# A change to a kernel

A Trainium2 kernel in raw Bass. Each change is traced through the code before it is run; then its result is given, and at the end why.

## The inputs

From the reference program:

~~~python
D_MODEL = 1024
BATCH = 1
SEQ = 256
DEPTH = 2
HEAD_DIM = 64
NSA_HEADS = 8
NSA_GROUPS = 2
NSA_HPG = NSA_HEADS // NSA_GROUPS
CMP_LEN = 32
CMP_STRIDE = 16
CMP_HIDDEN = 256
SEL_BLK = 64
N_SEL = 16
WINDOW = 512
DSA_HEADS = 8
DSA_KV_RANK = 128
IDX_HEADS = 8
IDX_DIM = 64
DSA_TOPK = 256
DIFF_HEADS = 8
DIFF_DIM = 64
D_FF = 4 * D_MODEL
NUM_BUCKETS = 32
MAX_DISTANCE = 128
REL_HEADS = NSA_HEADS + DSA_HEADS
QBLK = 128
N_EVEN = (DEPTH + 1) // 2
N_ODD = DEPTH // 2
ALPHA = (2 * DEPTH) ** 0.25
BETA = (8 * DEPTH) ** -0.25
NEG_INF = -1e30
BIG = 1e9
EPS = 1e-5
NSA_Q = NSA_HEADS * HEAD_DIM
NSA_KV = 2 * NSA_GROUPS * HEAD_DIM
NSA_GATE = NSA_HEADS * 3
DSA_Q = DSA_HEADS * HEAD_DIM
EVEN_SIZES = (NSA_Q, NSA_KV, NSA_KV, NSA_KV, NSA_GATE, DSA_Q, DSA_KV_RANK, IDX_HEADS * IDX_DIM, IDX_DIM, IDX_HEADS)
EVEN_IN = sum(EVEN_SIZES)
EVEN_OUT = NSA_Q + DSA_HEADS * HEAD_DIM
ODD_IN = 3 * DIFF_HEADS * 2 * DIFF_DIM
ODD_OUT = DIFF_HEADS * 2 * DIFF_DIM
DEPTH_2 = 1
CONV_W = 5
def setup_inputs(seed=0):
    out = dict(first_inputs(seed))
    for name, value in second_inputs(seed + 1).items():
        if name != "x":
            out[name + "_2"] = value
    return out
def setup_inputs(seed=0):
    import zlib
    import numpy as np
    out = dict(_drawn_inputs(seed))
    spreads = {}
    factors = {'nsa_pe_k': 19.988,
     'dsa_kv_norm': 8.0,
     'diff_subln': 8.0,
     'dn_out_norm_2': 11.687,
     'q_norm_2': 27.356,
     'k_norm_2': 27.284,
     'norm_mix_post_2': 3.6,
     'norm_mlp_pre_2': 13.642,
     'norm_mlp_post_2': 51.804}
    for name, (base, spread) in spreads.items():
        noise = np.random.default_rng([zlib.crc32(name.encode()), seed]).standard_normal(out[name].shape)
        drawn = base * np.exp(spread * noise) if base else spread * noise
        out[name] = __import__('jax').numpy.asarray(drawn.astype(out[name].dtype))
    for name, factor in factors.items():
        out[name] = (out[name] * factor).astype(out[name].dtype)
    return out
~~~

## The kernel

This version passes the check below. Parts that the changes do not touch are left out, as marked.

~~~python
import math
from contextlib import ExitStack
from functools import partial
import numpy as np
import concourse.bass as bass
from concourse import mybir
F32 = mybir.dt.float32
F32R = mybir.dt.float32r
ALU = mybir.AluOpType
ACT = mybir.ActivationFunctionType
AX_X = mybir.AxisListType.X
ROOTS = "natural_log_exp_and_others"
# ... lines 13 to 57 left out
    at = np.where(dist >= 0, t5_bucket(dist), NUM_BUCKETS)
# ... lines 59 to 113 left out
    def at(self, *name):
        return self.told.get(name, (None, 1)) if self.counting else self.told[name]
# ... lines 116 to 127 left out
    def at(self, name, times=1):
        return self.sems.get(name), 16 * times
# ... lines 130 to 158 left out
        self.at, self.top = 0, 0
# ... lines 160 to 213 left out
        at, n = at_n
        w = w[:, at * n:at * n + n, :]
    return np.ascontiguousarray(w).reshape(P, -1)
def program(nc, I, out):
    ctx = ExitStack()
    with ctx:
        mem = Memory(nc)
        pe, act, vec, pool = (Signal(nc, ctx, n) for n in ("tensor", "scalar", "vector", "gpsimd"))
# ... lines 222 to 320 left out
        after = late_at + (6 + 2 * LEVELS) * P
# ... lines 322 to 1307 left out
        def feature_high(e, by, tag, t, i, dst, halves_, at, rows=P):
# ... lines 1309 to 1311 left out
        def feature_low(e, tag, t, i, dst, halves_, at, rows=P):
# ... lines 1313 to 1691 left out
        mem.at = after_cols
# ... lines 1693 to 1709 left out
        mem.at = two_at
# ... lines 1711 to 1727 left out
        mem.at = phase_base + 4640
# ... lines 1729 to 1735 left out
        o_acc = mem.take("o_acc", QT, 512)
# ... lines 1737 to 1742 left out
        mem.at = after_cols
# ... lines 1744 to 2044 left out
        def by_half(b, rows, n, at=0, groups=4):
# ... lines 2046 to 2052 left out
        before = {(0, 0): (0, 2), (0, 1): (0, 0), (1, 1): (1, 2), (1, 0): (1, 1)}
        def delta_tensor(e, d, t, first):
# ... lines 2055 to 2147 left out
            if real:
                b = ps.take(e, ("o", k), vec, "o_acc", k)
# ... lines 2150 to 2226 left out
        def delta_vector(e, d, t, first):
# ... lines 2228 to 2230 left out
            n_levels = LEVELS if real else 4
            gc, e_tot, e_gc, e_last, bg = (st[:, i, :] for i in range(5))
            beta = ba[0:C, t, 4 * d:4 * d + 4]
            parts, near, far, xs, ws = halves_of(k, B, C, real, back)
            N = HALF if real else C
            level = lambda l, back_, r: wide(half_masks[r, JOIN * back_ + l, 0:N])
            e.wait_ge(*act.at("e_tot_in", k))
            e.tensor_tensor(e_tot[0:C], e_tot[0:C], gc[0:C], ALU.subtract).then_inc(*vec.up("e_tot", k))
            e.wait_ge(*act.at("e_gc", k))
            e.tensor_tensor(bg[0:C], e_gc[0:C], beta, ALU.mult).then_inc(*vec.up("bg", k))
            yield
            Rv = ps.of(("R", k))[:, :].rearrange("p (h c) -> p h c", h=4)
            e.wait_ge(*pe.at("R", k))
            for h in range(4):
                e.scalar_tensor_tensor(B["a"][0:C, h, 0:C], Rv[0:C, h, 0:C], gc[0:C, h:h + 1], masks[0:C, 2 + back, 0:C],
                                       ALU.subtract, ALU.max).then_inc(*vec.up())
                if real:
                    e.scalar_tensor_tensor(B["qk"][0:C, h, 0:C], Rv[0:C, h, 0:C], gc[0:C, h:h + 1], masks[0:C, 4 + back, 0:C],
                                           ALU.subtract, ALU.min).then_inc(*vec.up())
            vec.also("R", k)
            yield
            K = ps.of(("K", k))
            e.wait_ge(*act.at("a", k))
            e.wait_ge(*pe.at("K", k))
            for h in range(4):
                e.scalar_tensor_tensor(B["a"][0:C, h, 0:C], K[0:C, h * P:h * P + C], beta[:, h:h + 1], B["a"][0:C, h, 0:C],
                                       ALU.mult, ALU.mult).then_inc(*vec.up())
            vec.also("a", k)
            yield
            e.wait_ge(*vec.at("a", k))
            for r in parts:
                e.tensor_tensor(xs[r, 0:4, :], B["a"][r, :, r], level(0, 1 - back, r), ALU.mult).then_inc(*vec.up())
            if real:
                e.memset(B["xT"][far, :, near], 0.0).then_inc(*vec.up())
            if k == (0, 2):
                lower_weights(e, OUT2 + 1)
            e.wait_ge(*act.at("aT", k))
            for r in parts:
                e.tensor_tensor(xs[r, 4:8, :], B["aT"][r, :, r], level(0, back, r), ALU.mult).then_inc(*vec.up())
            vec.also("x0", k)
            e.wait_ge(*vec.at("x0", k))
            e.tensor_tensor(xs, half_masks[0:C, 2 * JOIN, 0:N].unsqueeze(1).broadcast_to([C, 8, N]), xs, ALU.subtract).then_inc(
                *vec.up("x", k, 0))
            vec.also("xT", k, 0)
            yield
            for l in range(1, n_levels):
                b = ps.of(("w", k, l))
                e.wait_ge(*pe.at("w", k, l))
                if l == JOIN:
                    e.tensor_copy(ws[far], by_half(b, far, N)).then_inc(*vec.up("w", k, l))
                else:
                    e.tensor_tensor(ws, by_half(b, slice(0, C), N), level(l, 1 - back, slice(0, C)), ALU.mult).then_inc(*vec.up("w", k, l))
                if l == 3 and real:
                    e.tensor_tensor(B["qdec"], B["qdec"], cT[:, 0:4, cols_], ALU.mult).then_inc(*vec.up("qdec", k))
                yield
                b = ps.of(("xT", k, l))
                e.wait_ge(*pe.at("xT", k, l))
                if l == JOIN:
                    e.tensor_scalar(B["xT"][near, :, far], by_half(b, near, N), -1.0, None, ALU.mult).then_inc(*vec.up("xT", k, l))
                elif l == JOIN - 1:
                    e.tensor_tensor(xs[near, 0:4, :], xs[near, 0:4, :], by_half(b, near, N), ALU.subtract).then_inc(*vec.up("x", k, l))
                    for r in parts:
                        e.tensor_tensor(B["xT"][r, :, r], xs[r, 4:8, :], by_half(b, r, N, 4 * HALF), ALU.subtract).then_inc(*vec.up())
                    vec.also("xT", k, l)
                elif l == n_levels - 1:
                    e.tensor_tensor(xs[:, 4:8, :], xs[:, 4:8, :], by_half(b, slice(0, C), N, 4 * HALF), ALU.subtract).then_inc(
                        *vec.up("xT", k, l))
                else:
                    e.tensor_tensor(xs, xs, by_half(b, slice(0, C), N, 0, 8), ALU.subtract).then_inc(*vec.up("x", k, l))
                    vec.also("xT", k, l)
                yield
            if real:
                e.wait_ge(*act.at("qk", k))
                e.wait_ge(*pe.at("qk", k))
                e.tensor_tensor(B["qk"], B["qk"], by_head(ps.of(("qk", k)), P), ALU.mult).then_inc(*vec.up("qk", k))
                yield
            yield
            if real:
                e.wait_ge(*pe.at("o", k))
                b = ps.of(("o", k))[:, :]
                if first:
                    e.tensor_copy(o_acc[:, t, :], b).then_inc(*vec.up("o_acc", k))
                else:
                    e.tensor_tensor(o_acc[:, t, :], o_acc[:, t, :], b, ALU.add).then_inc(*vec.up("o_acc", k))
                    return
            b = ps.of(("s", k))
            e.wait_ge(*pe.at("s", k))
            if real:
                for h in range(4):
                    e.scalar_tensor_tensor(S[:, h, :], S[:, h, :], e_last[:, h:h + 1], b[:, tok(h)], ALU.mult,
                                           ALU.add).then_inc(*vec.up())
                vec.also("s", k)
# ... lines 2323 to 2329 stand in the diff
                for k, start in [c for c in waiting if c[1] == n]:
                    live.append(chunks(*k, k[1] == 2 or k[0] == k[1]))
                waiting = [c for c in waiting if c[1] > n]
                steps, done, left = (2 if n < 6 or n % 2 else 1), 0, []
                for i, c in enumerate(live):
                    if next(c, "end") != "end":
                        left.append(c)
                    while done * len(live) < steps * (i + 1):
                        next(axial, None)
                        done += 1
                live = left
                n += 1
            for _ in axial:
                pass
        AXIAL = [(pair, t) for pair in range(4) for t in range(QT)]
        def axial_tensor(e):
            for t in range(3):
                r = TT_ROWS[t]
                yield
                yield
                yield
                yield
                if t < 2:
                    if t == 1:
                        keep_running(e, 20, "rot", t)
                    b = ps.take(e, ("aT", t), act, "aT", t)
                    e.wait_ge(*vec.at("rot", t))
                    for i in range(4):
                        m = e.transpose(b[:, tok(i)], rot[:, 2 * i:2 * i + 2, :].rearrange("p a b -> p (a b)"), ident)
                    m.then_inc(*pe.up("aT", t))
                b = ps.take(e, ("akT", t), act, "akT", t)
                e.wait_ge(*vec.at("rot", t))
                e.transpose(b[:, 0:r], rot[0:r, 8:10, :].rearrange("p a b -> p (a b)"), ident[0:r, 0:r]).then_inc(*pe.up("akT", t))
                yield
            for step in range(len(AXIAL) + 2):
                u = step - 2
                if u >= 0:
                    pair, t = AXIAL[u]
                    g = pair // 2
                    if t == 0:
                        ps.take(e, ("heads2", pair), vec, "o", "axial", 4 + pair, hold=True)
                    o = ps.of(("heads2", pair))
                    e.wait_ge(*act.at("paT", u))
                    for kt in range(3):
                        r = TT_ROWS[kt]
                        for i, lo in enumerate(HALVES):
                            m = e.matmul(o[lo, tok(t)], av[0:r, kt, HALVES[g]], paT[u % 2][0:r, i, tok(kt)], start=kt == 0, stop=kt == 2)
                    m.then_inc(*pe.up("avalues", u))
                    if t == 1:
                        pe.also("heads2", pair)
                        ps.give(("heads2", pair))
                    yield
                u = step - 1
                if 0 <= u < len(AXIAL):
                    for i in range(2):
                        z = za[u % 2][:, i, :]
                        b = ps.take(e, ("aturn", u, i), act, "paT", u)
                        e.wait_ge(*act.at("ap", u, i))
                        e.transpose(b[:, 0:P], z[:, 0:P], ident)
                        e.transpose(b[:, P:2 * P], z[:, P:2 * P], ident)
                        e.transpose(b[0:META, 2 * P:3 * P], z[:, SEQ:L2], ident).then_inc(*pe.up("aturn", u, i))
                    yield
                u = step
                if u < len(AXIAL):
                    pair, t = AXIAL[u]
                    for i in range(2):
                        ps.take(e, ("alogits", u, i), act, "ae", u, i)
                    if u == 0:
                        e.wait_ge(*act.at("akT", 2))
                    for i, lo in enumerate(HALVES):
                        e.matmul(ps.of(("alogits", u, i))[:, 0:L2], aT[lo, pair, tok(t)], akT[lo, pair // 2, :],
                                 start=True, stop=True).then_inc(*pe.up("alogits", u, i))
                    yield
        def axial_scalar(e):
            for t in range(3):
                r = TT_ROWS[t]
                h0 = 0 if t < 2 else 8
                e.wait_ge(*(vec.at("rot", t - 1) if t else act.at("aq1")))
                e.activation(sqk[0:r, h0:10, :], aqk[0:r, t, h0:10, :], ACT.Square).then_inc(*act.up("rot_square", t))
                yield
# ... lines 2410 to 2522 left out
        def end_tensor(e):
# ... lines 2524 to 2527 left out
            for t in range(QT):
                b = ps.take(e, ("dn", t), vec, "dn", t)
                e.wait_ge(*vec.at("dn_gated", t))
                for h in range(4):
                    m = e.transpose(b[:, tok(h)], o_acc[:, t, tok(h)], ident)
# ... lines 2533 to 2619 left out
        def end_vector(e):
            for t in range(QT):
                o4 = o_acc[:, t, :].rearrange("p (h c) -> p h c", h=4)
# ... lines 2623 to 2630 left out
                e.tensor_tensor(o_acc[:, t, :], o_acc[:, t, :], z_tok[:, t, :], ALU.mult).then_inc(*vec.up("dn_gated", t))
# ... lines 2632 to 2851 left out
~~~

## The check

Each version is built for the chip and then run in the instruction-level simulator with its race detector on. The run must end, and the outputs must be finite and agree with the reference within bounds. A version can fail by a data race, a semaphore race, a deadlock, NaN or inf, wrong values, a read of memory that it has not written, or a refusal by the build. The simulator fills memory that was never written with NaN and refuses most reads of bytes that still belong to an earlier tile.

## Change 1, to the kernel above

~~~diff
--- before.py
+++ after.py
@@ -2323,7 +2323,7 @@
             else:
                 e.tensor_copy(S, by_head(b, P)).then_inc(*vec.up("s", k))
             yield
-        CHUNKS = (((0, 2), 0), ((1, 2), 0), ((0, 0), 0), ((1, 1), 0), ((0, 1), 4), ((1, 0), 4))
+        CHUNKS = (((0, 2), 0), ((0, 0), 0), ((1, 2), 4), ((1, 1), 4), ((0, 1), 4), ((1, 0), 8))
         def beside_axial(chunks, axial):
             live, waiting, n = [], list(CHUNKS), 0
             while live or waiting:
~~~

### Trace

1. The diff has one hunk, the tuple `CHUNKS`.
   - (0,2)@0 and (0,0)@0 keep their start and (0,1) stays @4. (1,2) and (1,1) go from 0 to 4, and (1,0) from 4 to 8.
   - List order changes with it. Every engine walked by `beside_axial` is touched, and so are the order of `ps.take`, the counts behind `pe/act/vec.at`, `S`, the per-chunk buffers and `o_acc`.

2. Does every chunk still start?
   - n=0 appends (0,2),(0,0), and waiting keeps those with start > 0.
   - n=4 appends (1,2),(1,1),(0,1), in that order. n=8 appends (1,0).
   - The loop condition is `live or waiting`, so none is dropped. `next(axial, None)` tolerates exhaustion, and `for _ in axial` drains the rest.

3. Is the state chain kept? `before` gives (0,0) after (0,2), (0,1) after (0,0), (1,1) after (1,2), and (1,0) after (1,1).
   - Start gaps before the change were 0, 4, 0, 4. After it they are 0, 4, 0, 4.
   - In each gap of 0 the metadata chunk stands first in the list. Within one direction the spacing is therefore unchanged.

4. Across directions only `o_acc` is visibly shared. `first` is `k[1] == 2 or k[0] == k[1]`.
   - Row t=0: (0,0) copies and (1,0) adds.
   - Row t=1: (1,1) copies with `e.tensor_copy(o_acc[:, t, :], b)`. (0,1) adds with `e.tensor_tensor(o_acc[:, t, :], o_acc[:, t, :], b, ALU.add)`.

5. Rounds of `delta_vector` for a real chunk, with LEVELS taken as 7 (128 = 2^7):
   - yields after bg, R, a and x make 4, and levels 1 to 6 give 12, for 16. The qk block is trip index 16, a bare yield is index 17, and the o block is index 18.
   - Old schedule: the (1,1) copy is at n=18, (0,1) qk at n=20 and the (0,1) add at n=22.
   - New schedule: the (1,1) copy is at n=22, (0,1) qk at n=20 and the (0,1) add at n=22.
   - Another LEVELS shifts all of these equally.

6. Row t=0: the (0,0) copy is at n=18. (1,0) starts at 8, so its qk is at n=24 and its add at n=26. The margin grew from 4 rounds to 8, and the vector qk result of (1,0) comes after the copy.

7. Row t=1: is program order right? Within n=22 the live list holds (1,1) before (0,1), so the copy is issued first. The value would be right if the copy has completed. Wrong initialisation is excluded.

8. Is completion ordered? The only wait printed before the add is `e.wait_ge(*pe.at("o", k))` for k=(0,1). No `vec.at("o_acc", (1, 1))` stands there.
   - In the old order the output matmul of (0,1) consumes `B["qk"]`, signalled by `vec.up("qk", k)` at n=20, after the copy at n=18. If it waits on that vector count, reaching the count implies that the copy finished.
   - In the new order that signal is issued at n=20, two rounds before the copy at n=22. The same wait proves nothing about the copy.

9. Could something between the two close it? After the copy, (1,1) runs `e.wait_ge(*pe.at("s", k))` and four `scalar_tensor_tensor` on `S`. None of these waits on the vector signal of the copy.
   - The s matmul of (1,1) has no data need of `o_acc`. The o matmul of (0,1) needs the state from (0,0), which is older.
   - The bank takes are `ps.take(e, ("o", k), vec, "o_acc", k)`. A take could wait on (1,1)'s release only if (0,1) received the same bank so soon. The rotation and the rest of `delta_tensor` are left out.
   - An axial vector step may fall between the chunks. Its lines are also left out.

10. Does vector issue order suffice? The Trainium skill's VectorE page says the DRAIN does not make a same-engine read-after-write safe and that a semaphore is needed, though it measured one intervening op as removing the staleness. Four S operations intervene, so values may be right on silicon. The kernel itself waits on its own engine in this pattern, as in `e.wait_ge(*vec.at("a", k))` and `e.wait_ge(*vec.at("x0", k))`, and the check runs a race detector.

11. Deadlock: all engines use the same tuple, and dependencies still point to earlier rounds or earlier list entries. `lower_weights` hangs on (0,2), which is unmoved. Reuse of the chunk buffers is in left-out lines and cannot be judged. No shape or allocation changes, so space is unaffected.

12. Weighing: the per-direction chains hold, and row t=0 is safer than before. Row t=1 of `o_acc` loses the four-round gap that ordered the (1,1) copy ahead of the (0,1) read and rewrite. The forecast is a data race on `o_acc[:, 1, :]`, with a small chance that an unseen wait through a bank or an axial step closes it.

Verdict before the run: it fails with a data race (chance of passing: 27 in 100).

### Result

The version failed with a data race.

~~~text
RaceCondition: Single-core race (core 0)
READ(o_acc_204) without proper synchronization with prior op WRITE(o_acc_204) which is DVE instruction #1165, but this READ is only synchronized with DVE instructions through #1160.
Prior Instruction I-12401 : DVE TensorCopy wait:S[tensor_delta]>=145 out=[dt.float32@o_acc_204_set+512:[[1024, 128], [1, 512]]] in=[dt.float32@bank6_set:[[512, 128], [1, 512]]]  update:S[vector_delta]++1
Current Instruction I-12408 : DVE TensorTensor wait:S[tensor_delta]>=147 out=[dt.float32@o_acc_204_set+512:[[1024, 128], [1, 512]]] in=[dt.float32@o_acc_204_set+512:[[1024, 128], [1, 512]], dt.float32@bank5_set:[[512, 128], [1, 512]]] op=AluOpType.add  update:S[vector_delta]++1
~~~

## Trying a fix

Step 8 found this. Write #1165, I-12401, is the `tensor_copy` of (1,1) into `o_acc` at +512. I-12408 is the add of (0,1): its `tensor_delta` >= 147 covers DVE only through #1160. The add needs its own wait on the copy's `o_acc` count.

~~~diff
--- before.py
+++ after.py
@@ -2312,4 +2312,5 @@
                     e.tensor_copy(o_acc[:, t, :], b).then_inc(*vec.up("o_acc", k))
                 else:
+                    e.wait_ge(*vec.at("o_acc", (t, t)))
                     e.tensor_tensor(o_acc[:, t, :], o_acc[:, t, :], b, ALU.add).then_inc(*vec.up("o_acc", k))
                     return
~~~

The copying chunk of row t is (t, t), and `CHUNKS` issues it before the adding chunk in both rows, so the wait orders read and rewrite after the copy and cannot deadlock on a later vector instruction. No increment or space total changes. A risk remains in what runs after the failing add: the tail of (1,0), now started at 8, and any left-out buffer or bank reuse that relied on the old starts. A pass is likely. Chance of passing: 83 in 100.

The patched version passed the check.

In the passing run the check found no other race behind the first, the later start of (1,0) included; the patched version was not run on a chip. The patch cures the fault: the add now waits for the copy it reads. All of `CHUNKS` is kept. For row 0 the new wait is likely redundant. Delaying (0,1) in `CHUNKS` could also restore the gap, untested.

## Why change 1 failed

The rule is the one the message applies: a read on VectorE needs a wait or an explicit drain that covers the earlier write on the same engine, even in program order. The VectorE skill page agrees, but it measured one intervening DVE operation as removing the staleness. Four `S` operations stand between here, so a chip would likely be right (not run). Before the change, the qk signal of (0,1) came after the copy and likely protected the add.

The trace in hindsight. The forecast was right. Steps 7 and 8 decided it and hold: program order is correct, but nothing the add waited on came after the copy. Step 5 assumed LEVELS is 7. Step 8 assumed that the output matmul waits on qk, and step 9 left the bank takes and axial steps open. The lines behind the first two assumptions are left out, and no run prints them. The failing run settles that no wait, bank take or axial step ordered the copy before the add, and the patched version's pass bears out the missing wait. Step 10's doubt about silicon stays open, since no chip run is shown.

To carry over. When start rounds of interleaved chunks change, recheck every buffer that two chunks share, also when both use it on one engine: find the signal that proved the first write complete, and recount whether it is still issued after that write.
